# A change to a kernel

A Trainium2 kernel in Tile for eight cores. Each change is traced through the code before it is run; then its result is given, and at the end why.

## The inputs

From the reference program:

~~~python
D_MODEL = 1024
BATCH = 1
SEQ = 512
DEPTH = 2
HEAD_DIM = 64
GRID_W = 64
NEG_INF = -1e30
MLA_HEADS = 4
MLA_NOPE = 64
MLA_ROPE = 32
MLA_V = 64
Q_LORA = 256
KV_LORA = 128
ROPE_THETA = 10000.0
Q_BLOCK = 128
SWA_HEADS = 4
SWA_KV_HEADS = 2
SWA_HALF = 128
NA_HEADS = 4
NA_KH_MAX = 8
NA_KW = 16
DIL_CONFIGS = ((128, 1), (512, 4), (2048, 16))
DIL_GROUPS = 3
DIL_HEADS = 4
T5_BUCKETS = 32
T5_MAX_DIST = 1024
T5_HEADS = SWA_HEADS + DIL_GROUPS * DIL_HEADS
N_BRANCH = 4
BRANCH_W = 256
D_FF = 4 * D_MODEL
PLE_DIM = 256
SPLIT_WIDTHS = (Q_LORA, KV_LORA, MLA_ROPE,
                SWA_HEADS * HEAD_DIM, SWA_KV_HEADS * HEAD_DIM, SWA_KV_HEADS * HEAD_DIM,
                3 * NA_HEADS * HEAD_DIM, 3 * DIL_GROUPS * DIL_HEADS * HEAD_DIM,
                N_BRANCH * D_MODEL)
IN_COLS = sum(SPLIT_WIDTHS)
kernel_name = 'hybrid_gated_parallel_encoder'
_drawn_inputs = setup_float32
def setup_float32(seed: int = 0) -> dict:
    key = jax.random.key(0)
    ks = jax.random.split(key, 22)
    beta = (8 * DEPTH) ** -0.25
    def nrm(k, shape, scale):
        return jax.random.normal(k, shape, jnp.float32) * scale
    L = DEPTH
    return {
        'x': nrm(ks[0], (BATCH, SEQ, D_MODEL), 1.0),
        'p': nrm(ks[1], (DEPTH, BATCH, SEQ, PLE_DIM), 1.0),
        'ln_emb_g': 1.0 + nrm(ks[2], (D_MODEL,), 0.02),
        'ln_emb_b': nrm(ks[3], (D_MODEL,), 0.02),
        'rel_bias': nrm(ks[4], (T5_BUCKETS, T5_HEADS), 0.2),
        'w_in': nrm(ks[5], (L, D_MODEL, IN_COLS), D_MODEL ** -0.5),
        'mla_q_norm': 1.0 + nrm(ks[6], (L, Q_LORA), 0.02),
        'mla_w_uq': nrm(ks[7], (L, Q_LORA, MLA_HEADS * (MLA_NOPE + MLA_ROPE)), Q_LORA ** -0.5),
        'mla_kv_norm': 1.0 + nrm(ks[8], (L, KV_LORA), 0.02),
        'mla_w_ukv': nrm(ks[9], (L, KV_LORA, MLA_HEADS * (MLA_NOPE + MLA_V)), KV_LORA ** -0.5),
        'swa_sink': nrm(ks[10], (L, SWA_HEADS), 1.0),
        'na_rpb': nrm(ks[11], (L, NA_HEADS, 2 * NA_KH_MAX - 1, 2 * NA_KW - 1), 0.2),
        'w_branch': nrm(ks[12], (L, N_BRANCH, BRANCH_W, D_MODEL), BRANCH_W ** -0.5),
        'w_out': nrm(ks[13], (L, D_MODEL, D_MODEL), beta * D_MODEL ** -0.5),
        'ln1_g': 1.0 + nrm(ks[14], (L, D_MODEL), 0.02),
        'ln1_b': nrm(ks[15], (L, D_MODEL), 0.02),
        'w_ff1': nrm(ks[16], (L, D_MODEL, D_FF), beta * D_MODEL ** -0.5),
        'w_ff2': nrm(ks[17], (L, D_FF, D_MODEL), beta * D_FF ** -0.5),
        'w_ple': nrm(ks[18], (L, PLE_DIM, D_MODEL), beta * PLE_DIM ** -0.5),
        'w_ple_gate': nrm(ks[19], (L, D_MODEL, D_MODEL), D_MODEL ** -0.5),
        'ln2_g': 1.0 + nrm(ks[20], (L, D_MODEL), 0.02),
        'ln2_b': nrm(ks[21], (L, D_MODEL), 0.02),
    }
def setup_float32(seed=0):
    import zlib
    import numpy as np
    out = dict(_drawn_inputs(seed))
    spreads = {}
    factors = {'ln_emb_g': 2.865,
     'ln_emb_b': 2.749,
     'rel_bias': 8.0,
     'mla_q_norm': 8.0,
     'mla_kv_norm': 8.0,
     'swa_sink': 64.0,
     'na_rpb': 7.831}
    for name, (base, spread) in spreads.items():
        noise = np.random.default_rng([zlib.crc32(name.encode()), seed]).standard_normal(out[name].shape)
        drawn = base * np.exp(spread * noise) if base else spread * noise
        out[name] = jnp.asarray(drawn.astype(out[name].dtype))
    for name, factor in factors.items():
        out[name] = (out[name] * factor).astype(out[name].dtype)
    return out
def setup_inputs():
    return {k: jnp.asarray(v).astype(jnp.bfloat16) for k, v in setup_float32(0).items()}
~~~

## The kernel

This version passes the check below. Parts that the changes do not touch are left out, as marked.

~~~python
import numpy as np
from concourse import bass, mybir
BF = mybir.dt.bfloat16
F32 = mybir.dt.float32
F16 = mybir.dt.float16
ALU = mybir.AluOpType
ACT = mybir.ActivationFunctionType
AX = mybir.AxisListType
G8 = [list(range(8))]
C8 = ("core_a", "core_b", "hbm")
ALPHA = 4.0 ** 0.25
NEG = -1e30
def input_shard_spec():
    return {
        "x": (None, C8, None),
        "w_branch": (None, None, None, C8),
        "w_ff1": (None, None, C8),
        "w_ff2": (None, C8, None),
        "w_ple": (None, None, C8),
        "w_ple_gate": (None, None, C8),
    }
def _bf16(a):
    import ml_dtypes
    return np.ascontiguousarray(a).astype(ml_dtypes.bfloat16)
def _bucket(rel):
    n = np.abs(rel)
    big = 8 + (np.log(np.maximum(n, 1).astype(np.float32) / np.float32(8)) / np.float32(np.log(128.0)) * np.float32(8)).astype(np.int32)
    big = np.minimum(big, 15)
    return np.where(rel > 0, 16, 0) + np.where(n < 8, n, big)
def _tables():
# ... lines 31 to 50 left out
    st = np.clip(c - 8, 0, 48)
    okc = (c[None, :] >= st[:, None]) & (c[None, :] < st[:, None] + 16)
    nm = np.where(okc, 0.0, NEG)
    na = np.zeros((2, 128, 512), np.float32)
    na[0] = np.tile(nm, (2, 8))
# ... lines 56 to 71 left out
    rt = np.zeros((2, 128, 512), np.float32)
# ... lines 73 to 80 left out
def kernel(tc, ins, outs):
# ... lines 82 to 85 left out
    na_d = nc.inline_tensor(_bf16(na_np), name="tbl_na")
    fl_d = nc.inline_tensor(fl_np, name="tbl_fl")
    cs_d = nc.inline_tensor(np.ascontiguousarray(cs_np.astype(np.float32)), name="tbl_cs")
    rt_d = nc.inline_tensor(rt_np, name="tbl_rt")
# ... lines 90 to 95 left out
    eye_d = nc.inline_tensor(_bf16(eye_np), name="tbl_eye")
    tq_d = nc.dram_tensor("toep", [8, 1024], BF)
    pid = nc.sync.partition_id()
    par = nc.sync.snap(pid % 2)
# ... lines 100 to 102 left out
    def B(v, lo, hi):
        return v.with_bounds(min_val=lo, max_val=hi)
    def sel(a, b):
        return nc.sync.snap(B(a + par * B(b - a, -8000, 8000), 0, 7900))
# ... lines 107 to 117 left out
    with contextlib.ExitStack() as es:
        cp = es.enter_context(tc.sbuf_pool(name="const", bufs=1))
        wp = es.enter_context(tc.sbuf_pool(name="wts", bufs=1))
        ap = es.enter_context(tc.sbuf_pool(name="acts", bufs=1))
        tp = es.enter_context(tc.sbuf_pool(name="tmp", bufs=2))
        pp = es.enter_context(tc.psum_pool(name="ps", bufs=1))
        def psum(tag, shape=(128, 512), dt=F32):
            return pp.tile(list(shape), dt, tag=tag, name=tag, bufs={"m": 2, "s": 3, "o": 2, "g": 1}[tag])
        dma = nc.sync.dma_start
        adma = nc.scalar.dma_start
        es.enter_context(tc.manual_schedule(engines={mybir.EngineType.PE}))
        V, S, T = nc.vector, nc.scalar, nc.tensor
        SYNC = mybir.DependencyInfo(mybir.DependencyClass.Sync, mybir.DependencyReason.DATA)
        def ldma(out, in_, after=None):
            d = nc.sync.dma_start(out=out, in_=in_)
            if after is not None:
                tc.add_manual_dep(d.ins, after.ins.name, SYNC, reason="hold the load back")
            return d
        def allgather(dst, src, pattern="R p f -> S p R f"):
            with tc.collective(replica_groups=G8, shared_outs=[dst], sems=1) as cc:
                (recv,) = cc.sems
                inc = cc.remote_dma_broadcast_einops(dst, src, remote_sem=recv, repeat=pattern)
                cc.wait_inc(recv, inc, acquire=[dst])
        def alltoall(dst, src, pattern="R p S f -> S p R f"):
            with tc.collective(replica_groups=G8, shared_outs=[dst], sems=1) as cc:
                (recv,) = cc.sems
                inc = cc.remote_dma_broadcast_einops(dst, src, remote_sem=recv, rearrange=pattern)
                cc.wait_inc(recv, inc, acquire=[dst])
        xt = ap.tile([64, 1024], BF, name="xt", tag="bigD")
        dma(xt[:], ins["x"][0, :, :])
        cst_b = cp.tile([128, 768], BF, name="cst_b")
        adma(cst_b[:, 0:256], eye_d[:, 0:256])
        I, J = cst_b[:, 0:128], cst_b[:, 128:256]
        mmask = cst_b[:, 256:768]
        lnrE = cp.tile([16, 128], BF, name="lnrE")
        for j, nm in enumerate(("ln_emb_g", "ln_emb_b")):
            adma(lnrE[8 * j : 8 * j + 8, :], ins[nm][:].rearrange("(a b) -> a b", b=128))
        lnr = cp.tile([64, 128], BF, name="lnr")
        for j, nm in enumerate(("ln1_g", "ln1_b", "ln2_g", "ln2_b")):
            adma(lnr[16 * j : 16 * j + 16, :], ins[nm][:, :].rearrange("l (a b) -> (l a) b", b=128))
        scr = cp.tile([128, 8], F32, name="scr")
        nc.gpsimd.memset(scr[:], 1.0)
        def warm(func, after=None):
            S.activation(scr[0:1, 0:1], scr[0:1, 1:2] if after is None else after, func, scale=0.0)
        warm(ACT.Sqrt)
        fl = cp.tile([128, 8], F32, name="fl")
        dma(fl[:], fl_d[bass.ds(pid, 1), :, :].rearrange("o p f -> (o p) f"))
        fA, fB, fB8, fS, penA, penB = (fl[:, i : i + 1] for i in range(6))
        mhalf = cp.tile([128, 1], F32, name="mhalf")
        nc.gpsimd.memset(mhalf[:], -0.5)
        ones = cp.tile([128, 128], BF, name="ones")
        nc.gpsimd.memset(ones[:], 1.0)
        onem = cp.tile([128, 128], BF, name="onem")
        nc.gpsimd.memset(onem[:], 1.0 / 1024)
        W = []
        for l in range(2):
# ... lines 174 to 177 left out
            ):
                w[nm] = wp.tile(shp, BF, name=f"w{nm}{l}")
            W.append(w)
        def wcols(l, off, n):
            return ins["w_in"][l, :, bass.ds(off, n)].rearrange("(k p) c -> p k c", p=128)
        def load_x(l, after=None):
            w = W[l]
            w["x"] = wp.tile([128, 8, 448], BF, name=f"wx{l}", tag="wx")
            ldma(w["x"][:, :, 0:416], ins["w_in"][l, :, 0:416].rearrange("(k p) c -> p k c", p=128), after)
            nc.gpsimd.tensor_copy(w["x"][:, :, 416:432], w["x"][:, :, 400:416])
            nc.gpsimd.tensor_copy(w["x"][:, :, 432:448], w["x"][:, :, 384:400])
        def load_proj(l, after=None, names=("q", "k", "qk0", "v")):
            w = W[l]
            for nm, n in (("qk0", 128), ("q", 128), ("k", 128), ("v", 192)):
                if nm not in names:
                    continue
                w[nm] = wp.tile([128, 8, n], BF, name=f"w{nm}{l}", tag=f"w{nm}")
            for nm, parts in (("q", ("q1", "q2")), ("k", ("k1", "k2")), ("qk0", ("q0", "k0")), ("v", ("v0", "v1", "v2"))):
                if nm not in names:
                    continue
                for j, o in enumerate(parts):
                    ldma(w[nm][:, :, j * 64 : j * 64 + 64], wcols(l, offs[o], 64), after)
        def load_mla(l, after=None):
            w = W[l]
            ldma(w["gq"][:], ins["mla_q_norm"][l, :].rearrange("(k p) -> p k", p=128), after)
            ldma(w["gkv"][:], ins["mla_kv_norm"][l, :].rearrange("(k p) -> p k", p=128), after)
            ldma(w["uq"][:, :, 0:96], ins["mla_w_uq"][l, :, bass.ds(hh * 96, 96)].rearrange("(k p) c -> p k c", p=128), after)
            nc.gpsimd.tensor_copy(w["uq"][:, :, 96:112], w["uq"][:, :, 80:96])
            nc.gpsimd.tensor_copy(w["uq"][:, :, 112:128], w["uq"][:, :, 64:80])
            ldma(w["ukv"][:], ins["mla_w_ukv"][l, :, bass.ds(hh * 128, 128)], after)
            nc.gpsimd.tensor_scalar(w["uq"][:], w["uq"][:], fA, None, op0=ALU.mult)
            nc.gpsimd.tensor_scalar(w["ukv"][:, 0:64], w["ukv"][:, 0:64], fA, None, op0=ALU.mult)
        def load_gates(l, after=None):
            W[l]["g"] = wp.tile([128, 8, 4, 128], BF, name=f"wg{l}", tag="wg")
            for n in range(4):
                ldma(W[l]["g"][:, :, n, :], wcols(l, pid * 128 + (4000 + 1024 * n), 128), after)
        def load_br(l, after=None):
            wb = ins["w_branch"]
            for n, (half, slot) in enumerate(((0, 0), (1, 0), (1, 1), (0, 2))):
                ldma(W[l]["br"][half * 64 : half * 64 + 64, slot, :, :], wb[l, n, :, :].rearrange("(h p) c -> p h c", p=64), after)
        def load_o(l, after=None):
            W[l]["o"] = wp.tile([128, 8, 1024], BF, name=f"wo{l}", tag="wo")
            for j in range(2):
                ldma(W[l]["o"][:, 4 * j : 4 * j + 4, :], ins["w_out"][l, 512 * j : 512 * j + 512, :].rearrange("(k p) c -> p k c", p=128), after)
        def load_ff(l, after1=None, after2=None):
            w = W[l]
            for nm, shp in (("f1", [128, 8, 512]), ("f2", [128, 4, 1024]), ("pg", [128, 8, 128])):
                w[nm] = wp.tile(shp, BF, name=f"w{nm}{l}", tag=f"w{nm}")
            ldma(w["f1"][:], ins["w_ff1"][l, :, :].rearrange("(k p) c -> p k c", p=128), after1)
            ldma(w["pg"][:], ins["w_ple_gate"][l, :, :].rearrange("(k p) c -> p k c", p=128), after1)
            ldma(w["f2"][:], ins["w_ff2"][l, :, :].rearrange("(k p) c -> p k c", p=128), after2 or after1)
        rb = cp.tile([99, 4], BF, name="rb")
        nc.gpsimd.memset(rb[0:96, :], 0.0)
        dma(rb[96:99, :], rb_d[96:99, :])
        oht = ap.tile([99, 1024], BF, name="oht", tag="bigB")
# ... lines 233 to 239 left out
        nr = ap.tile([2, 1024], BF, name="nr", tag="res")
        nc.gpsimd.memset(nr[:], NEG)
        with nc.allow_non_contiguous_dma(reason="small relative bias table"):
# ... lines 243 to 247 left out
        csown = cp.tile([128, 64], F32, name="csown")
        dma(csown[64:128, :], cs_d[:, bass.ds(pid * 64, 64)])
        load_mla(0)
        sk = cp.tile([128, 2], BF, name="sk")
# ... lines 252 to 254 left out
        sink = cp.tile([128, 2, 3], F32, name="sink")
        nc.gpsimd.memset(sink[:], NEG)
        load_proj(0, None, ("q", "k", "qk0"))
        selt = cp.tile([128, 384], BF, name="selt")
        dma(selt[:], sel_d[bass.ds(par, 1), :, :].rearrange("o p f -> (o p) f"))
        selq, selk, fBI = selt[:, 0:128], selt[:, 128:256], selt[:, 256:384]
        rt = cp.tile([128, 512], F32, name="rt")
        dma(rt[:], rt_d[bass.ds(par, 1), :, :].rearrange("o p f -> (o p) f"))
        nam = ap.tile([128, 512], BF, name="nam", tag="nam")
        dma(nam[:], na_d[bass.ds(par, 1), :, :].rearrange("o p f -> (o p) f"))
        def bc(t, n, m, inner):
            a = t.unsqueeze(2) if inner else t.unsqueeze(1)
            return a.to_broadcast([128, n, m])
        lncE = cp.tile([128, 16], F32, name="lncE")
        lnc = cp.tile([128, 64], F32, name="lnc")
        hall = ap.tile([128, 8, 512], F16, name="hall")
        hall4 = hall[:].rearrange("p k (r t) -> p k r t", t=64)
        def spin(n, rhs=None):
            d = psum("g")
            for _ in range(n):
                T.matmul(d[:], lhsT=J, rhs=mmask if rhs is None else rhs, start=True, stop=True)
        def layernorm(z, g, b, name, split=True, send=True, mid=None, warm_pe=True, post=None):
            zz = tp.tile([128, 512], BF, name="zz", bufs=1)
            S.activation(zz[:, 0:256], z[:, 0:256], ACT.Square)
            V.tensor_tensor(zz[:, 256:512], z[:, 256:512], z[:, 256:512], op=ALU.mult)
            st = psum("s")
            st2 = psum("s")
            for k in range(8):
                T.matmul(st[:, 0:64], lhsT=onem[:], rhs=z[:, k * 64 : k * 64 + 64], start=(k == 0), stop=(k == 7))
            for k in range(8):
                T.matmul(st2[:, 0:64], lhsT=onem[:], rhs=zz[:, k * 64 : k * 64 + 64], start=(k == 0), stop=(k == 7))
            if mid:
                mid()
            elif warm_pe:
                spin(8)
            mean = tp.tile([128, 64], F32, name="mean")
            V.tensor_copy(mean[:], st[:, 0:64])
            msq = tp.tile([128, 64], F32, name="msq")
            V.scalar_tensor_tensor(msq[:], st[:, 0:64], 1.0, mean[:], op0=ALU.mult, op1=ALU.mult)
            var = tp.tile([128, 64], F32, name="var")
            V.scalar_tensor_tensor(var[:], st2[:, 0:64], 1e-5, msq[:], op0=ALU.add, op1=ALU.subtract)
            rs = tp.tile([128, 64], F32, name="rs")
            V.tensor_scalar(var[:], var[:], 1e-5, None, op0=ALU.max)
            S.activation(rs[:], var[:], ACT.Sqrt)
            z3 = z[:].rearrange("p (k t) -> p k t", t=64)
            zc = tp.tile([128, 8, 64], F32, name="zc", bufs=1)
            V.tensor_tensor(zc[:], z3, bc(mean[:], 8, 64, False), op=ALU.subtract)
            V.reciprocal(rs[:], rs[:])
            V.tensor_tensor(zc[:, 5:8], zc[:, 5:8], bc(rs[:], 3, 64, False), op=ALU.mult)
            V.tensor_tensor(zc[:, 0:5], zc[:, 0:5], bc(rs[:], 5, 64, False), op=ALU.mult)
            h = ap.tile([128, 8, 64], F16, name=name, tag="h", bufs=2)
            KD = 5
            t_ = tp.tile([128, KD, 64], F32, name="lnt", bufs=1)
            lo = None
            u_ = h
            if split:
                u_ = tp.tile([128, 8, 64], F32, name="lnu", bufs=1)
            for k in range(KD, 8):
                S.activation(u_[:, k, :], zc[:, k, :], ACT.Identity, scale=g[:, k : k + 1], bias=b[:, k : k + 1])
            V.tensor_tensor(t_[:], zc[:, 0:KD], bc(g[:, 0:KD], KD, 64, True), op=ALU.mult)
            V.tensor_tensor(u_[:, 0:KD], t_[:], bc(b[:, 0:KD], KD, 64, True), op=ALU.add)
            if split:
                V.tensor_copy(h[:, 0:KD], u_[:, 0:KD])
                S.activation(h[:, KD:8], u_[:, KD:8], ACT.Copy)
                lo = tp.tile([128, 8, 64], F16, name="hlo", bufs=1)
                V.tensor_tensor(lo[:, 0:KD], u_[:, 0:KD], h[:, 0:KD], op=ALU.subtract)
                V.tensor_tensor(lo[:, KD:8], u_[:, KD:8], h[:, KD:8], op=ALU.subtract)
            hv = h[:].rearrange("p k t -> p (k t)")
            if send:
                allgather(hall4, h[:], "R p k t -> S p k R t")
            if post:
                spin(2, hv)
                post()
            elif not split and warm_pe:
                spin(10, hv)
            return hv, lo
        hk_ = []
        def toeplitz_rows():
            lnp = psum("s", [128, 16], BF)
            T.transpose(lnp[:, 0:16], lnrE[:, :], I[0:16, 0:16])
            V.tensor_copy(lncE[:], lnp[:, 0:16])
            trow = ap.tile([4, 1024], BF, name="trow", tag="bigC")
            for c in range(2):
                cs_ = slice(c * 512, c * 512 + 512)
                tps = psum("o")
                T.matmul(tps[0:4, :], lhsT=rb[:], rhs=oht[:, cs_], start=True, stop=True)
                S.activation(trow[:, cs_], tps[0:4, :], ACT.Copy)
                V.scalar_tensor_tensor(trow[0:2, cs_], nr[:, cs_], penB[0:2], tps[0:2, :], op0=ALU.add, op1=ALU.max)
            nc.gpsimd.dma_start(tq_d[0:4, :], trow[:, :])
            hank = ap.tile([128, 4, 896], BF, name="hank", tag="bigD")
            nc.gpsimd.dma_start(hank[:], bass.AP(tq_d, 0, [[1, 128], [1024, 4], [1, 896]]))
            hk_.append(hank)
        xps = psum("m", [128, 512], BF)
        for k in range(8):
            T.transpose(xps[:, k * 64 : k * 64 + 64], xt[:, k * 128 : k * 128 + 128], I[0:64, 0:64])
        zx = ap.tile([128, 512], BF, name="zx", tag="z")
        V.tensor_copy(zx[:], xps[:])
        with tc.high_priority():
            h, hlo = layernorm(zx, lncE[:, 0:8], lncE[:, 8:16], "hE", mid=toeplitz_rows)
        for l in range(2):
            V.tensor_scalar(sink[:, l, 1:2], sk[:, l : l + 1], fA, penB, op0=ALU.mult, op1=ALU.add)
        I16 = cp.tile([128, 128], F16, name="I16")
        nc.gpsimd.tensor_copy(I16[:], I)
        bias = [None] * 4
        def bias_table(u):
            hank = hk_[0]
            bt = cp.tile([128, 4, 512], BF, name=f"bias{u}")
            for i in range(4):
                bp = psum("oog"[i % 3])
                T.matmul(bp[:], lhsT=J, rhs=hank[:, (2, 3, 0, 1)[u], 384 - 128 * i : 896 - 128 * i], start=True, stop=(u < 2))
                if u >= 2:
                    T.matmul(bp[:], lhsT=I, rhs=nam[:], start=False, stop=True)
                if u == 1 and i % 2:
                    V.tensor_copy(bt[:, i, :], bp[:])
                else:
                    S.activation(bt[:, i, :], bp[:], ACT.Copy)
            bias[u] = bt
        q0h = ap.tile([128, 512], F16, name="q0h")
        q0l = ap.tile([128, 512], F16, name="q0l")
        k0h = ap.tile([128, 512], F16, name="k0h")
        k0l = ap.tile([128, 512], F16, name="k0l")
        q1p = ap.tile([128, 512], F16, name="q1p")
        q2p = ap.tile([128, 512], F16, name="q2p")
        vt = ap.tile([128, 4, 3, 65], F16, name="vt")
        xn = ap.tile([128, 4, 64], F32, name="xn")
        yn = ap.tile([128, 13, 64], F16, name="yn")
        mxb = ap.tile([128, 4, 128], F16, name="mxb")
        k1p = ap.tile([128, 512], F16, name="k1p")
        k2p = ap.tile([128, 512], F16, name="k2p")
        k0m = ap.tile([128, 512], F16, name="k0m")
        es_ = ap.tile([128, 4, 3], F32, name="es")
# ... lines 386 to 390 left out
        zer = cp.tile([128, 128], BF, name="zer")
        nc.gpsimd.memset(zer[:], 0.0)
        ms = ap.tile([128, 2, 64], F32, name="ms")
        yt1 = ap.tile([128, 512], F16, name="yt1")
        yt2 = ap.tile([128, 512], F16, name="yt2")
        mrecv = ap.tile([128, 8, 64], F16, name="mrecv")
        precv = ap.tile([128, 8, 64], F16, name="precv")
        pw = []
        pts = {}
        def ple_load(l, after):
            pts[l] = ap.tile([128, 4, 256], BF, name=f"pt{l}", tag="pt")
            ldma(pts[l][:], ins["p"][l, 0, :, :].rearrange("(i q) c -> q i c", q=128), after)
            ldma(W[l]["ple"][:], ins["w_ple"][l, :, :].rearrange("(k p) c -> p k c", p=128), after)
        def ple_table(l):
            pT = ap.tile([128, 2, 512], BF, name="pT", tag="ff")
            for k in range(2):
                ptp = psum("go"[k], [128, 512], BF)
                for i in range(4):
                    T.transpose(ptp[:, i * 128 : i * 128 + 128], pts[l][:, i, k * 128 : k * 128 + 128], I)
                if k:
                    V.tensor_copy(pT[:, k, :], ptp[:])
                else:
                    S.activation(pT[:, k, :], ptp[:], ACT.Copy)
            pwp = psum("o")
            for k in range(2):
                T.matmul(pwp[:], lhsT=W[l]["ple"][:, k, :], rhs=pT[:, k, :], start=(k == 0), stop=(k == 1))
            pwt = cp.tile([128, 512], F16, name=f"pw{l}")
            S.activation(pwt[:], pwp[:], ACT.Copy, scale=0.5)
            pw.append(pwt)
        for l in range(2):
            w = W[l]
            def hk(k):
                return hall[:, k, :]
            def htok(k, i):
                return hall[:, k, i * 128 : i * 128 + 128]
            with tc.high_priority():
# ... lines 427 to 433 left out
                csq = tp.tile([128, 192], BF, name="csq")
# ... lines 435 to 438 left out
                rka = tp.tile([128, 64], F32, name="rka")
                rkb = tp.tile([128, 64], F32, name="rkb")
# ... lines 441 to 446 left out
                msr = tp.tile([128, 2, 64], F32, name="msr", bufs=1)
                S.activation(msr[:], ms[:], ACT.Sqrt)
                warm(ACT.Exp, msr[0:1, 0, 0:1])
                V.reciprocal(msr[:], msr[:])
                gq = (w["gq"][:, 0:1], w["gq"][:, 1:2], w["gkv"][:])
                for c in range(3):
                    V.scalar_tensor_tensor(xn[:, c, :], cps[:, c * 64 : c * 64 + 64], gq[c], msr[:, c // 2, :], op0=ALU.mult, op1=ALU.mult)
                xg = tp.tile([128, 2, 4, 64], F16, name="xg", bufs=1)
                S.activation(xg[:, 0], xn[:], ACT.Copy)
                V.tensor_tensor(xg[:, 1], xn[:], xg[:, 0], op=ALU.subtract)
                xall = ap.tile([128, 8, 512], F16, name="xall", tag="bigA")
                allgather(xall[:].rearrange("p a (r t) -> p a r t", t=64), xg[:].rearrange("p e a t -> p (e a) t"), "R p a t -> S p a R t")
            tg = {}
            gps = {}
            def gate(n, k0=0, k1=8):
                if k0 == 0:
                    gps[n] = psum("g")
                gp = gps[n]
                for k in range(k0, k1):
                    T.matmul(gp[:], lhsT=w["g"][:, k, n, :], rhs=hk(k), start=(k == 0), stop=(k == 7))
                if k1 < 8:
                    return
                t = ap.tile([128, 512], F16, name=f"tg{n}")
                S.activation(t[:], gp[:], ACT.Tanh, scale=0.5)
                tg[n] = t
# ... lines 472 to 474 left out
            mx = tp.tile([128, 4, 3], F32, name="mx", bufs=1)
            def span(u, i):
                return (max(0, i - 1) * 128, min(4, i + 2) * 128) if u == 1 else (0, 512)
            def rowmax(u, blocks=range(4)):
                qt, kt_ = qk[u][0]
                for i in blocks:
                    a, b = span(u, i)
                    s_ = psum("s")
                    T.matmul(s_[:, a:b], lhsT=qt[krows[u], i * 128 : i * 128 + 128], rhs=kt_[krows[u], a:b], start=True, stop=True)
                    js = tp.tile([128, 512], BF, name="js")
                    V.tensor_tensor_reduce(js[:, a:b], s_[:, a:b], bias[bs[u]][:, i, a:b], 1.0, sink[:, l, u : u + 1], ALU.add, ALU.max, mx[:, i, 2 - u : 3 - u])
# ... lines 486 to 496 left out
            def qk0(k0, k1):
                for k in range(k0, k1):
                    r_ = T.matmul(xps[:], lhsT=w["qk0"][:, k, :], rhs=hk(k), start=(k == 0), stop=(k == 7))
                return r_
            xo = tp.tile([128, 512], F16, name="xo", bufs=1)
            if l == 0:
                xlast = qk0(0, 8)
                S.activation(xo[:], xps[:], ACT.Copy)
                lnp2 = psum("s", [128, 64], BF)
                T.transpose(lnp2[:], lnr[:, :], I[0:64, 0:64])
                V.tensor_copy(lnc[:], lnp2[:])
                bias_table(1)
                rowmax(1, (0, 1))
                bias_table(2)
                rowmax(1, (2, 3))
            else:
                qk0(0, 4)
                rowmax(1, (0, 1, 2))
                xlast = qk0(4, 8)
                S.activation(xo[:], xps[:], ACT.Copy)
                rowmax(1, (3,))
            if l == 0:
                load_proj(0, xlast, ("v",))
                ldma(cst_b[:, 256:768], eye_d[:, 256:768], xlast)
                load_gates(0, xlast)
                load_br(0, xlast)
                load_o(0, xlast)
                load_ff(0, xlast)
                ple_load(0, xlast)
            else:
                load_gates(1, xlast)
                load_o(1, xlast)
                load_ff(1, xlast)
                ple_load(1, xlast)
            rowmax(2, (0, 1))
            with tc.high_priority():
                uqp = psum("m")
                T.matmul(uqp[:], lhsT=selq, rhs=xo[:], start=True, stop=False)
                for n_, (e, k) in enumerate(((0, 0), (0, 1), (1, 0), (1, 1))):
                    T.matmul(uqp[:], lhsT=w["uq"][:, k, :], rhs=xall[:, 4 * e + k, :], start=False, stop=(n_ == 3))
# ... lines 537 to 540 left out
                qf = tp.tile([128, 512], F32, name="qf", bufs=1)
# ... lines 542 to 546 left out
            tl = tp.tile([128, 512], F16, name="tl", bufs=1)
            nc.gpsimd.tensor_copy(k0l[64:128, :], xall[64:128, 7, :])
            nc.gpsimd.tensor_copy(k0m[64:96, :], xall[64:96, 3, :])
            nc.gpsimd.tensor_tensor(q0l[0:64, :], qf[0:64, :], q0h[0:64, :], op=ALU.subtract)
            nc.gpsimd.tensor_tensor(tl[64:128, :], qf[64:128, :], q0h[64:128, :], op=ALU.subtract)
            rowmax(2, (2, 3))
            if l == 0:
                bias_table(0)
            vown = tp.tile([128, 4, 64], F16, name="vown", bufs=1)
            for i2 in range(2):
                vps = psum("o")
                for e in range(2):
                    for k in range(8):
                        vlast = T.matmul(vps[:, e * 192 : e * 192 + 192], lhsT=htok(k, 2 * i2 + e), rhs=w["v"][:, k, :], start=(k == 0), stop=(k == 7))
                vv = vps[:, 0:384].rearrange("p (e u c) -> p e u c", e=2, u=3)
                S.activation(vown[:, 2 * i2 : 2 * i2 + 2, :], vv[:, :, 0, :], ACT.Copy, scale=fB)
                S.activation(vt[:, 2 * i2 : 2 * i2 + 2, 1:3, 0:64], vv[:, :, 1:3, :], ACT.Copy)
                rowmax(0, (2 * i2, 2 * i2 + 1))
            if l == 0:
                load_x(1, vlast)
                load_proj(1, vlast)
                load_mla(1, vlast)
                load_br(1, vlast)
# ... lines 570 to 572 left out
            vx = tp.tile([128, 256], F16, name="vx", bufs=1)
            S.activation(vx[:], vup[:, 0:256], ACT.Copy, scale=fA)
            nc.gpsimd.tensor_tensor(vt[:, :, 0, 0:64], vx[:].rearrange("p (i c) -> p i c", i=4), vown[:], op=ALU.add)
            gate(0)
            if l == 0:
                bias_table(3)
            mb = tp.tile([128, 4], F32, name="mb")
            V.reduce_max(mb[:], mx[:], axis=AX.X)
            mt = tp.tile([128, 4, 3], F32, name="mt")
# ... lines 582 to 598 left out
            ah = ap.tile([128, 512], F32, name=f"ah{l}", tag="ah", bufs=2)
            nc.gpsimd.tensor_scalar(ah[:], h, ALPHA, None, op0=ALU.mult)
            PTa = ap.tile([128, 3, 4, 512], F16, name="PTa", tag="bigD")
            y2all = ap.tile([128, 8, 512], F16, name="y2all", tag="bigC")
            y1all = ap.tile([128, 8, 512], F16, name="y1all", tag="bigB")
# ... lines 604 to 606 left out
            def tiles(hf, j, u):
                return [i for i in (2 * hf, 2 * hf + 1) if u != 1 or abs(i - j) <= 1]
            def scores(hf, j, u):
                ti = tiles(hf, j, u)
                if not ti:
                    return
                jb = slice(j * 128, j * 128 + 128)
                a, b = ti[0] * 128, ti[-1] * 128 + 128
                s_ = psum("s")
                for n_, (qt, kt_) in enumerate(qk[u]):
                    T.matmul(s_[:, 0 : b - a], lhsT=kt_[:, jb], rhs=qt[:, a:b], start=(n_ == 0), stop=False)
                for i in ti:
                    T.matmul(s_[:, i * 128 - a : i * 128 - a + 128], lhsT=bias[bs[u]][:, i, jb], rhs=I, start=False, stop=(i == ti[-1]))
                S.activation(PTa[:, u, j, a:b], s_[:, 0 : b - a], ACT.Exp)
            def pv(hf, j):
                for i in (2 * hf, 2 * hf + 1):
                    for u in (1, 2, 0):
                        if i in tiles(hf, j, u):
                            T.matmul(opv[hf][:, i % 2, u, :], lhsT=PTa[:, u, j, i * 128 : i * 128 + 128], rhs=vt[:, j, u, :], start=False, stop=(j == 3 and i % 2 == 1 and u == 0))
            def normalise(hf):
                hs = slice(2 * hf, 2 * hf + 2)
                den = tp.tile([128, 2, 3], F32, name="den")
                V.tensor_tensor(den[:], opv[hf][:, :, :, 64], es_[:, hs, :], op=ALU.add)
                ds = tp.tile([128, 2], F32, name="ds")
                V.reduce_sum(ds[:], den[:], axis=AX.X)
                V.tensor_scalar(ds[:], ds[:], fB, None, op0=ALU.mult)
                f3 = tp.tile([128, 2, 3], F32, name="f3")
                V.scalar_tensor_tensor(f3[:], den[:], fA, ds[:].unsqueeze(2).to_broadcast([128, 2, 3]), op0=ALU.mult, op1=ALU.add)
                V.reciprocal(f3[:], f3[:])
                V.tensor_tensor(ynv[:, hs], opv[hf][:, :, :, 0:64], f3[:].unsqueeze(3).to_broadcast([128, 2, 3, 64]), op=ALU.mult)
# ... lines 637 to 656 left out
            for hf in range(2):
                o = psum("o")
                T.matmul(o[:, 0:390], lhsT=zer[:], rhs=mmask[:, 0:390], start=True, stop=False)
                opv[hf] = o[:, 0:390].rearrange("p (i u c) -> p i u c", i=2, u=3)
                for j in range(4):
                    scores(hf, j, 1)
                    scores(hf, j, 2)
                    if pend:
# ... lines 665 to 676 left out
            bps = {}
            def branch(hf, group, tags):
                for n, tg_ in zip(group, tags):
                    bps[n] = psum(tg_)
                for hd in range(4):
                    for n in group:
                        src, half, slot, odd = where[n]
                        rows = slice(half * 64, half * 64 + 64)
                        T.matmul(bps[n][:, 0:256], lhsT=w["br"][rows, slot, hd, :], rhs=src[rows, 2 * hd + odd, hf * 256 : hf * 256 + 256], start=(hd == 0), stop=(hd == 3))
            def gated(n, hf):
                gb = tp.tile([128, 256], F16, name="gb", bufs=3)
                V.scalar_tensor_tensor(gb[:], tg[n][:, hf * 256 : hf * 256 + 256], 1.0, bps[n][:, 0:256], op0=ALU.add, op1=ALU.mult)
                return gb
            def addto(x, y, o_):
                V.tensor_tensor(o_, x[:], y[:], op=ALU.add)
            acc = ap.tile([128, 512], F16, name="accf")
            def summed(a, b, o_=None):
                if o_ is None:
                    t = tp.tile([128, 256], F16, name="acc", bufs=2)
                    o_ = t[:]
                V.tensor_tensor(o_, a, b, op=ALU.add)
                return o_
            branch(0, (2, 3), "mm")
            a2 = gated(2, 0)[:]
            gate(1)
            branch(0, (1, 0), "ss")
            a2 = summed(a2, gated(1, 0)[:])
            a2 = summed(a2, gated(0, 0)[:])
            gate(3)
            summed(a2, gated(3, 0)[:], acc[:, 0:256])
            branch(1, (1, 0), "so")
            a2 = summed(gated(1, 1)[:], gated(0, 1)[:])
            branch(1, (2, 3), "mm")
            a2 = summed(a2, gated(2, 1)[:])
            summed(a2, gated(3, 1)[:], acc[:, 256:512])
            warm(ACT.Sqrt, acc[0:1, 0:1])
            alltoall(mrecv[:], acc[:].rearrange("p (s t) -> p s t", t=64))
            ple_table(l)
            spin(2, acc[:])
            z = ap.tile([128, 512], F16, name="z1", tag="z")
# ... lines 717 to 725 left out
            ah1 = ap.tile([128, 512], F32, name=f"ah1{l}", tag="ah", bufs=2)
            nc.gpsimd.tensor_scalar(ah1[:], h1, ALPHA, None, op0=ALU.mult)
            f = ap.tile([128, 4, 512], BF, name="ff")
            for c in range(4):
# ... lines 730 to 734 left out
                rl = tp.tile([128, 512], BF, name="rl")
                S.activation(rl[:], fp[:], ACT.Relu)
                V.tensor_tensor(f[:, c, :], rl[:], rl[:], op=ALU.mult)
            if l == 0:
                pass
# ... lines 740 to 742 left out
            pgt = tp.tile([128, 512], F16, name="pgt", bufs=1)
            S.activation(pgt[:], pgp[:], ACT.Tanh, scale=0.5)
            warm(ACT.Sqrt, pgt[0:1, 0:1])
            ple = tp.tile([128, 8, 64], F16, name="ple", bufs=1)
            V.scalar_tensor_tensor(ple[:].rearrange("p s t -> p (s t)"), pgt[:], 1.0, pw[l][:], op0=ALU.add, op1=ALU.mult)
            alltoall(precv[:], ple[:])
            res = ap.tile([128, 512], F32, name=f"res{l}", tag="res")
            nc.gpsimd.tensor_tensor(res[:], ah1[:], precv[:].rearrange("p k t -> p (k t)"), op=ALU.add)
            z2 = ap.tile([128, 512], F16, name="z2", tag="z")
            pieces = ((0, 4), (4, 6), (6, 8))
            frs = []
            for n_, (k0, k1) in enumerate(pieces):
                nk = k1 - k0
                fo = ap.tile([128, 8, nk, 64], F16, name=f"fo{n_}", tag=("bigA", "bigD", "ot")[n_])
# ... lines 757 to 765 left out
                frecv = ap.tile([128, 8, nk * 64], F16, name=f"frecv{n_}", tag=("bigB", "bigC", "pt")[n_])
# ... lines 767 to 775 left out
        oall = wp.tile([64, 2, 8, 512], BF, name="oall", tag="wo")
        ot = ap.tile([64, 2, 512], BF, name="ot")
# ... lines 778 to 793 left out
~~~

## The check

Each version is built for the chip and then run in the instruction-level simulator with its race detector on. The run must end, and the outputs must be finite and agree with the reference within bounds. A version can fail by a data race, a semaphore race, a deadlock, NaN or inf, wrong values, a read of memory that it has not written, or a refusal by the build. The simulator fills memory that was never written with NaN and refuses most reads of bytes that still belong to an earlier tile. Tile gives a tile its slot at its first write; tiles of one tag take their slots in the order in which the code first writes them, while other ready work may be reordered; a deadlock over slots is found when the kernel is built.

## Change 1, to the kernel above

~~~diff
--- before.py
+++ after.py
@@ -152,14 +152,12 @@
         lnrE = cp.tile([16, 128], BF, name="lnrE")
         for j, nm in enumerate(("ln_emb_g", "ln_emb_b")):
             adma(lnrE[8 * j : 8 * j + 8, :], ins[nm][:].rearrange("(a b) -> a b", b=128))
-        lnr = cp.tile([64, 128], BF, name="lnr")
-        for j, nm in enumerate(("ln1_g", "ln1_b", "ln2_g", "ln2_b")):
-            adma(lnr[16 * j : 16 * j + 16, :], ins[nm][:, :].rearrange("l (a b) -> (l a) b", b=128))
         scr = cp.tile([128, 8], F32, name="scr")
         nc.gpsimd.memset(scr[:], 1.0)
         def warm(func, after=None):
             S.activation(scr[0:1, 0:1], scr[0:1, 1:2] if after is None else after, func, scale=0.0)
         warm(ACT.Sqrt)
+        lnr = cp.tile([64, 128], BF, name="lnr")
         fl = cp.tile([128, 8], F32, name="fl")
         dma(fl[:], fl_d[bass.ds(pid, 1), :, :].rearrange("o p f -> (o p) f"))
         fA, fB, fB8, fS, penA, penB = (fl[:, i : i + 1] for i in range(6))
@@ -255,13 +253,13 @@
         sink = cp.tile([128, 2, 3], F32, name="sink")
         nc.gpsimd.memset(sink[:], NEG)
         load_proj(0, None, ("q", "k", "qk0"))
+        for j, nm in enumerate(("ln1_g", "ln1_b", "ln2_g", "ln2_b")):
+            dma(lnr[16 * j : 16 * j + 16, :], ins[nm][:, :].rearrange("l (a b) -> (l a) b", b=128))
         selt = cp.tile([128, 384], BF, name="selt")
         dma(selt[:], sel_d[bass.ds(par, 1), :, :].rearrange("o p f -> (o p) f"))
         selq, selk, fBI = selt[:, 0:128], selt[:, 128:256], selt[:, 256:384]
         rt = cp.tile([128, 512], F32, name="rt")
-        dma(rt[:], rt_d[bass.ds(par, 1), :, :].rearrange("o p f -> (o p) f"))
         nam = ap.tile([128, 512], BF, name="nam", tag="nam")
-        dma(nam[:], na_d[bass.ds(par, 1), :, :].rearrange("o p f -> (o p) f"))
         def bc(t, n, m, inner):
             a = t.unsqueeze(2) if inner else t.unsqueeze(1)
             return a.to_broadcast([128, n, m])
@@ -287,18 +285,17 @@
                 mid()
             elif warm_pe:
                 spin(8)
-            mean = tp.tile([128, 64], F32, name="mean")
-            V.tensor_copy(mean[:], st[:, 0:64])
             msq = tp.tile([128, 64], F32, name="msq")
-            V.scalar_tensor_tensor(msq[:], st[:, 0:64], 1.0, mean[:], op0=ALU.mult, op1=ALU.mult)
+            S.activation(msq[:], st[:, 0:64], ACT.Square)
             var = tp.tile([128, 64], F32, name="var")
             V.scalar_tensor_tensor(var[:], st2[:, 0:64], 1e-5, msq[:], op0=ALU.add, op1=ALU.subtract)
             rs = tp.tile([128, 64], F32, name="rs")
-            V.tensor_scalar(var[:], var[:], 1e-5, None, op0=ALU.max)
+            vi = V.tensor_scalar(var[:], var[:], 1e-5, None, op0=ALU.max)
             S.activation(rs[:], var[:], ACT.Sqrt)
             z3 = z[:].rearrange("p (k t) -> p k t", t=64)
             zc = tp.tile([128, 8, 64], F32, name="zc", bufs=1)
-            V.tensor_tensor(zc[:], z3, bc(mean[:], 8, 64, False), op=ALU.subtract)
+            zi = V.tensor_tensor(zc[:], z3, bc(st[:, 0:64], 8, 64, False), op=ALU.subtract)
+            tc.add_manual_dep(zi.ins, vi.ins.name, SYNC, reason="variance first")
             V.reciprocal(rs[:], rs[:])
             V.tensor_tensor(zc[:, 5:8], zc[:, 5:8], bc(rs[:], 3, 64, False), op=ALU.mult)
             V.tensor_tensor(zc[:, 0:5], zc[:, 0:5], bc(rs[:], 5, 64, False), op=ALU.mult)
@@ -329,10 +326,11 @@
                 spin(10, hv)
             return hv, lo
         hk_ = []
-        def toeplitz_rows():
+        def ln_rows():
             lnp = psum("s", [128, 16], BF)
             T.transpose(lnp[:, 0:16], lnrE[:, :], I[0:16, 0:16])
             V.tensor_copy(lncE[:], lnp[:, 0:16])
+        def toeplitz_rows():
             trow = ap.tile([4, 1024], BF, name="trow", tag="bigC")
             for c in range(2):
                 cs_ = slice(c * 512, c * 512 + 512)
@@ -341,7 +339,7 @@
                 S.activation(trow[:, cs_], tps[0:4, :], ACT.Copy)
                 V.scalar_tensor_tensor(trow[0:2, cs_], nr[:, cs_], penB[0:2], tps[0:2, :], op0=ALU.add, op1=ALU.max)
             nc.gpsimd.dma_start(tq_d[0:4, :], trow[:, :])
-            hank = ap.tile([128, 4, 896], BF, name="hank", tag="bigD")
+            hank = ap.tile([128, 4, 896], BF, name="hank", tag="bigC")
             nc.gpsimd.dma_start(hank[:], bass.AP(tq_d, 0, [[1, 128], [1024, 4], [1, 896]]))
             hk_.append(hank)
         xps = psum("m", [128, 512], BF)
@@ -350,25 +348,30 @@
         zx = ap.tile([128, 512], BF, name="zx", tag="z")
         V.tensor_copy(zx[:], xps[:])
         with tc.high_priority():
-            h, hlo = layernorm(zx, lncE[:, 0:8], lncE[:, 8:16], "hE", mid=toeplitz_rows)
+            h, hlo = layernorm(zx, lncE[:, 0:8], lncE[:, 8:16], "hE", mid=ln_rows)
+        toeplitz_rows()
         for l in range(2):
             V.tensor_scalar(sink[:, l, 1:2], sk[:, l : l + 1], fA, penB, op0=ALU.mult, op1=ALU.add)
         I16 = cp.tile([128, 128], F16, name="I16")
         nc.gpsimd.tensor_copy(I16[:], I)
         bias = [None] * 4
-        def bias_table(u):
+        def bias_table(u, tags="oog"):
             hank = hk_[0]
             bt = cp.tile([128, 4, 512], BF, name=f"bias{u}")
             for i in range(4):
-                bp = psum("oog"[i % 3])
+                bp = psum(tags[i % len(tags)])
                 T.matmul(bp[:], lhsT=J, rhs=hank[:, (2, 3, 0, 1)[u], 384 - 128 * i : 896 - 128 * i], start=True, stop=(u < 2))
                 if u >= 2:
                     T.matmul(bp[:], lhsT=I, rhs=nam[:], start=False, stop=True)
-                if u == 1 and i % 2:
+                if u == 3 or (u == 1 and i % 2):
                     V.tensor_copy(bt[:, i, :], bp[:])
                 else:
                     S.activation(bt[:, i, :], bp[:], ACT.Copy)
+                yield
             bias[u] = bt
+        def run(g):
+            for _ in g:
+                pass
         q0h = ap.tile([128, 512], F16, name="q0h")
         q0l = ap.tile([128, 512], F16, name="q0l")
         k0h = ap.tile([128, 512], F16, name="k0h")
@@ -407,10 +410,7 @@
                 ptp = psum("go"[k], [128, 512], BF)
                 for i in range(4):
                     T.transpose(ptp[:, i * 128 : i * 128 + 128], pts[l][:, i, k * 128 : k * 128 + 128], I)
-                if k:
-                    V.tensor_copy(pT[:, k, :], ptp[:])
-                else:
-                    S.activation(pT[:, k, :], ptp[:], ACT.Copy)
+                S.activation(pT[:, k, :], ptp[:], ACT.Copy)
             pwp = psum("o")
             for k in range(2):
                 T.matmul(pwp[:], lhsT=W[l]["ple"][:, k, :], rhs=pT[:, k, :], start=(k == 0), stop=(k == 1))
@@ -447,10 +447,11 @@
                 msr = tp.tile([128, 2, 64], F32, name="msr", bufs=1)
                 S.activation(msr[:], ms[:], ACT.Sqrt)
                 warm(ACT.Exp, msr[0:1, 0, 0:1])
-                V.reciprocal(msr[:], msr[:])
+                msi = tp.tile([128, 2, 64], F32, name="msi", bufs=1)
+                V.reciprocal(msi[:], msr[:])
                 gq = (w["gq"][:, 0:1], w["gq"][:, 1:2], w["gkv"][:])
                 for c in range(3):
-                    V.scalar_tensor_tensor(xn[:, c, :], cps[:, c * 64 : c * 64 + 64], gq[c], msr[:, c // 2, :], op0=ALU.mult, op1=ALU.mult)
+                    V.scalar_tensor_tensor(xn[:, c, :], cps[:, c * 64 : c * 64 + 64], gq[c], msi[:, c // 2, :], op0=ALU.mult, op1=ALU.mult)
                 xg = tp.tile([128, 2, 4, 64], F16, name="xg", bufs=1)
                 S.activation(xg[:, 0], xn[:], ACT.Copy)
                 V.tensor_tensor(xg[:, 1], xn[:], xg[:, 0], op=ALU.subtract)
@@ -505,9 +506,9 @@
                 lnp2 = psum("s", [128, 64], BF)
                 T.transpose(lnp2[:], lnr[:, :], I[0:64, 0:64])
                 V.tensor_copy(lnc[:], lnp2[:])
-                bias_table(1)
+                run(bias_table(1))
                 rowmax(1, (0, 1))
-                bias_table(2)
+                run(bias_table(2))
                 rowmax(1, (2, 3))
             else:
                 qk0(0, 4)
@@ -516,6 +517,8 @@
                 S.activation(xo[:], xps[:], ACT.Copy)
                 rowmax(1, (3,))
             if l == 0:
+                ldma(nam[:], na_d[bass.ds(par, 1), :, :].rearrange("o p f -> (o p) f"), xlast)
+                ldma(rt[:], rt_d[bass.ds(par, 1), :, :].rearrange("o p f -> (o p) f"), xlast)
                 load_proj(0, xlast, ("v",))
                 ldma(cst_b[:, 256:768], eye_d[:, 256:768], xlast)
                 load_gates(0, xlast)
@@ -528,7 +531,6 @@
                 load_o(1, xlast)
                 load_ff(1, xlast)
                 ple_load(1, xlast)
-            rowmax(2, (0, 1))
             with tc.high_priority():
                 uqp = psum("m")
                 T.matmul(uqp[:], lhsT=selq, rhs=xo[:], start=True, stop=False)
@@ -549,24 +551,20 @@
             nc.gpsimd.tensor_copy(k0m[64:96, :], xall[64:96, 3, :])
             nc.gpsimd.tensor_tensor(q0l[0:64, :], qf[0:64, :], q0h[0:64, :], op=ALU.subtract)
             nc.gpsimd.tensor_tensor(tl[64:128, :], qf[64:128, :], q0h[64:128, :], op=ALU.subtract)
+            rowmax(2, (0, 1))
+            if l == 0:
+                run(bias_table(0))
             rowmax(2, (2, 3))
-            if l == 0:
-                bias_table(0)
             vown = tp.tile([128, 4, 64], F16, name="vown", bufs=1)
             for i2 in range(2):
                 vps = psum("o")
                 for e in range(2):
                     for k in range(8):
-                        vlast = T.matmul(vps[:, e * 192 : e * 192 + 192], lhsT=htok(k, 2 * i2 + e), rhs=w["v"][:, k, :], start=(k == 0), stop=(k == 7))
+                        T.matmul(vps[:, e * 192 : e * 192 + 192], lhsT=htok(k, 2 * i2 + e), rhs=w["v"][:, k, :], start=(k == 0), stop=(k == 7))
+                    rowmax(0, ((0, 1), (2,), (3,), ())[2 * i2 + e])
                 vv = vps[:, 0:384].rearrange("p (e u c) -> p e u c", e=2, u=3)
                 S.activation(vown[:, 2 * i2 : 2 * i2 + 2, :], vv[:, :, 0, :], ACT.Copy, scale=fB)
                 S.activation(vt[:, 2 * i2 : 2 * i2 + 2, 1:3, 0:64], vv[:, :, 1:3, :], ACT.Copy)
-                rowmax(0, (2 * i2, 2 * i2 + 1))
-            if l == 0:
-                load_x(1, vlast)
-                load_proj(1, vlast)
-                load_mla(1, vlast)
-                load_br(1, vlast)
             vup = psum("g")
             for i in range(4):
                 T.matmul(vup[:, i * 64 : i * 64 + 64], lhsT=xall[:, 2, i * 128 : i * 128 + 128], rhs=w["ukv"][:, 64:128], start=True, stop=True)
@@ -574,8 +572,6 @@
             S.activation(vx[:], vup[:, 0:256], ACT.Copy, scale=fA)
             nc.gpsimd.tensor_tensor(vt[:, :, 0, 0:64], vx[:].rearrange("p (i c) -> p i c", i=4), vown[:], op=ALU.add)
             gate(0)
-            if l == 0:
-                bias_table(3)
             mb = tp.tile([128, 4], F32, name="mb")
             V.reduce_max(mb[:], mx[:], axis=AX.X)
             mt = tp.tile([128, 4, 3], F32, name="mt")
@@ -654,6 +650,7 @@
                     cc.wait_inc(r2, i2_, acquire=[y2all[64:128, :, hc]])
                     cc.wait_inc(r1, i1_, acquire=[y1all[:, :, hc]])
             pend = None
+            late = bias_table(3, "g") if l == 0 else iter(())
             for hf in range(2):
                 o = psum("o")
                 T.matmul(o[:, 0:390], lhsT=zer[:], rhs=mmask[:, 0:390], start=True, stop=False)
@@ -661,6 +658,8 @@
                 for j in range(4):
                     scores(hf, j, 1)
                     scores(hf, j, 2)
+                    if (hf, j) != (0, 0):
+                        next(late, None)
                     if pend:
                         pv(*pend)
                         if pend == (0, 3):
@@ -692,23 +691,25 @@
             acc = ap.tile([128, 512], F16, name="accf")
             def summed(a, b, o_=None):
                 if o_ is None:
-                    t = tp.tile([128, 256], F16, name="acc", bufs=2)
+                    t = tp.tile([128, 256], F16, name="acc", bufs=3)
                     o_ = t[:]
                 V.tensor_tensor(o_, a, b, op=ALU.add)
                 return o_
+            gate(3)
             branch(0, (2, 3), "mm")
-            a2 = gated(2, 0)[:]
+            a0 = gated(2, 0)[:]
+            a0 = summed(a0, gated(3, 0)[:])
             gate(1)
-            branch(0, (1, 0), "ss")
-            a2 = summed(a2, gated(1, 0)[:])
-            a2 = summed(a2, gated(0, 0)[:])
-            gate(3)
-            summed(a2, gated(3, 0)[:], acc[:, 0:256])
-            branch(1, (1, 0), "so")
-            a2 = summed(gated(1, 1)[:], gated(0, 1)[:])
+            branch(0, (0, 1), "ss")
+            a0 = summed(a0, gated(0, 0)[:])
+            b1 = gated(1, 0)
             branch(1, (2, 3), "mm")
-            a2 = summed(a2, gated(2, 1)[:])
-            summed(a2, gated(3, 1)[:], acc[:, 256:512])
+            a1 = gated(2, 1)[:]
+            summed(a0, b1[:], acc[:, 0:256])
+            a1 = summed(a1, gated(3, 1)[:])
+            branch(1, (0, 1), "so")
+            a1 = summed(a1, gated(0, 1)[:])
+            summed(a1, gated(1, 1)[:], acc[:, 256:512])
             warm(ACT.Sqrt, acc[0:1, 0:1])
             alltoall(mrecv[:], acc[:].rearrange("p (s t) -> p s t", t=64))
             ple_table(l)
@@ -736,7 +737,10 @@
                 S.activation(rl[:], fp[:], ACT.Relu)
                 V.tensor_tensor(f[:, c, :], rl[:], rl[:], op=ALU.mult)
             if l == 0:
-                pass
+                load_x(1, ff_first)
+                load_proj(1, ff_first)
+                load_mla(1, ff_first)
+                load_br(1, ff_first)
             pgp = psum("g")
             for k in range(8):
                 T.matmul(pgp[:], lhsT=w["pg"][:, k, :], rhs=hk(k), start=(k == 0), stop=(k == 7))
~~~

### Trace

1. The hunks, in diff order.
- `lnr`: its four loads move from the `adma` queue near the top to `dma` after `load_proj(0, ...)`.
- `rt` and `nam`: their `dma` lines beside the tile declarations go.
- `layernorm`: `mean` goes; ScalarE squares `st`; `zc` reads `st` through a broadcast; a Sync dep runs from `vi` to `zi`.
- `ln_rows` is split from `toeplitz_rows`; `hank` moves from tag bigD to bigC; `toeplitz_rows()` is called after the layernorm.
- `bias_table` becomes a generator with `tags`, and `run` drains it.
- `ple_table`: both copies go to ScalarE. The reciprocal gets a new tile `msi`.
- `nam` and `rt`: `ldma(..., xlast)` is added after the l == 0 / else block that holds the bias tables.
- `rowmax(2, ...)`, `bias_table(0)` and `rowmax(0, ...)` move; the layer-1 loads move from `vlast` to `ff_first`.
- `bias_table(3)` becomes `late` on tag "g", stepped inside the score loop.
- Gates and branches are reordered, and "acc" gets bufs=3.

2. `lnr`. First read: `T.transpose(lnp2[:], lnr[:, :], I[0:64, 0:64])` at l == 0, after the `xps` projection. The writes cover rows 0:16, 16:32, 32:48 and 48:64 under the same name, and stand earlier in the code. All 64 rows are written before the transpose.

3. `layernorm`. Is the operand legal? `zi` takes `z3` from SBUF and `st` from PSUM, so one PSUM tensor input; the Trainium skill's PSUM page allows at most one for VectorE. `S.activation(msq[:], st[:, 0:64], ACT.Square)` reads PSUM fp32 and writes SBUF. ScalarE and VectorE both read st's bank, but `var` needs `msq`, `vi` needs `var`, and `zi` waits for `vi`, so the reads are ordered. The dep goes forward on one engine, with no cycle. `msq` is still the square of the mean.

4. PSUM tag "s" in the first layernorm: `st`, `st2` and `lnp` are three tiles in 3 slots. `st` is now held until `zi`, which needs only `st`, `st2` and `zx`. No later "s" tile feeds `zi`, so no wait closes on itself.

5. `hank` on bigC, with one slot in `ap`. `trow` holds it first; its last read is `nc.gpsimd.dma_start(tq_d[0:4, :], trow[:, :])`. The write of `hank` reads `tq_d`, and so must follow that DMA anyway. Size: 4*896*2 = 7168 bytes, below `y2all` at 8*512*2 = 8192, so the tag does not grow.

6. Can `y2all`, the next bigC tile, be written before `hank` is finished with? `hank` is last read by `late`. `next(late, None)` is skipped at (0,0), then runs at (0,1), (0,2), (0,3) and (1,0), which trace blocks i = 0, 1, 2, 3; the call at (1,1) sets `bias[3]`. `pend == (0, 3)` comes up at (1,0), after that trip's `next`, so all four matmuls are traced by then. The body of exchange is left out; the slot rule puts y2all's write after hank's readers, and those readers do not need `y2all`. `bs` is left out too, so where `bias[3]` is used cannot be seen.

7. Tag "g" has one slot. Before the loop `gate(0)` ends with a Tanh read; each `late` block ends with `V.tensor_copy(bt[:, i, :], bp[:])`, which frees the bank for the next. No `late` step needs a later gate.

8. `nam`. Who writes it before the first read? The line `dma(nam[:], na_d[...])` near the top is removed. The only write left in the printed lines is `ldma(nam[:], na_d[bass.ds(par, 1), :, :]..., xlast)`. Above it, at l == 0, stand `run(bias_table(1))`, `rowmax(1, (0, 1))`, `run(bias_table(2))` and `rowmax(1, (2, 3))`.

For u = 1 the test `if u >= 2` is false, so `nam` is not touched. For u = 2 it is true, and every trip i = 0, 1, 2, 3 issues `T.matmul(bp[:], lhsT=I, rhs=nam[:], start=False, stop=True)`. `run` drains the generator at once, so these four reads are traced before the load. Only `bias_table(3)` falls after it.

9. Could an order still save the read? Dependencies follow the order in which accesses are traced: the load comes after the matmuls, so it is a write after a read and is held behind them, not ahead. PE is on a manual schedule, so the matmuls keep their place. `after=xlast` does not bring the load forward: `xlast` is a matmul traced before these. `nam` is the only tile named in tag "nam" in the printed lines, so no other write under that name fills it. All 128 x 512 elements are unwritten when PE streams them, which the simulator holds as NaN. The products would go on into `bias[2]`.

10. `rt` moved in the same way. The visible lines show no read of it before the new load; lines 427 to 446 and 537 to 546 are left out, so its reader cannot be fixed. `mmask` keeps its load; the first layernorm has `mid`, so its `spin(8)` is not called.

11. The v projection: `vps` on "o" stays held while `rowmax(0, ((0, 1), (2,), (3,), ())[2 * i2 + e])` uses "s" banks. Blocks 0, 1, 2 and 3 are each covered once. `bias_table(0)` is drained ahead of this, so its "o" tiles precede `vps`. Different banks keep the groups apart.

12. Branches. "gb" has 3 slots: (2,0), (3,0), (0,0), then (1,0) in slot 0 after its sum. (2,1) takes slot 1, (3,1) slot 2, and (0,1) slot 0 after `summed(a0, b1[:], acc[:, 0:256])`, which stands earlier. "acc" has 3 slots and four temporaries; the fourth takes slot 0, whose `a0` was consumed two sums before. `gate(3)` and `gate(1)` precede their `gated` uses, and `gate(0)` ran earlier.

13. The layer-1 loads name `ff_first`, whose definition is not printed; lines 730 to 734 are left out, and nothing is concluded from that. The loads still precede the l = 1 reads. `msi` is written whole before its three reads.

14. Weighing. The steps on layernorm, `hank`, the branch slots and the PSUM tags close. Step 8 does not: the second matmul of `bias_table(2)` reads `nam` before its only write, on every schedule and on all cores. NaN in `bias[2]` would be the consequence, and the read itself comes first. The forecast is a read of memory never written.

Verdict before the run: it reads memory that it has not written, or goes out of bounds (chance of passing: 3 in 100).

### Result

The version read memory that it had not written, or went out of bounds.

~~~text
concourse.bass_interp.WorkerFailure: Worker process crashed during simulation: 1 (exit code 1), 2 (exit code 1), 3 (exit code 1), 5 (exit code 1), 6 (exit code 1), 7 (exit code 1), 8 (exit code 1)
Worker 1 raised RuntimeError: Attempt to read data for sbuf tensor nam_191 (id: 39) accessed memory that's uninitialized
(The other workers' errors are in this exception's `raised`, and on stderr.)
~~~

## Trying a fix

Step 8 found this: the message's uninitialized `nam_191` is the `nam` tile, read by `run(bias_table(2))` before its only printed load. A repair must trace that load ahead of `run(bias_table(2))`; placed after `xlast` exists, it stays held back. The reader of `rt` likely follows its load.

~~~diff
--- before.py
+++ after.py
@@ -507,4 +507,5 @@
                 T.transpose(lnp2[:], lnr[:, :], I[0:64, 0:64])
                 V.tensor_copy(lnc[:], lnp2[:])
+                ldma(nam[:], na_d[bass.ds(par, 1), :, :].rearrange("o p f -> (o p) f"), xlast)
                 run(bias_table(1))
                 rowmax(1, (0, 1))
@@ -518,5 +519,4 @@
                 rowmax(1, (3,))
             if l == 0:
-                ldma(nam[:], na_d[bass.ds(par, 1), :, :].rearrange("o p f -> (o p) f"), xlast)
                 ldma(rt[:], rt_d[bass.ds(par, 1), :, :].rearrange("o p f -> (o p) f"), xlast)
                 load_proj(0, xlast, ("v",))
~~~

The load now fills all of `nam` before the four matmuls of `bias_table(2)`, which wait for it. Its added dependency is on `xlast`, an earlier matmul, so no cycle arises; no tile or slot is added. The hidden risks are an early reader of `rt`, the unprinted `ff_first`, and a use of `bias[3]` before `late` ends. The arrangement of the tables makes the last unlikely, so a pass is expected. Chance of passing: 87 in 100.

The patched version passed the check.

The pass confirms that tracing the `nam` load ahead of the tables cures the fault in the simulator; the patched version was not run on a chip. The load stays behind `xlast`, and gives up only its place after the two tables. A line directly before `run(bias_table(2))` would also stand ahead of the first read. The forecast's view of `bias[3]` guessed at the left-out `bs`, as the cause did, with "likely", at the reader of `rt`. The pass found no fault in either, but tested no hunk alone.

## Why change 1 failed

The deciding rule is that Tile takes dependencies from code order: a load written after its readers is ordered behind them, not ahead. Before the change, the `dma` line beside the declaration of `nam` stood ahead of every table and protected these reads.

The result on a chip would be at risk too: the matmul would add whatever bytes lie in that slot to `bias[2]`, which `rowmax(2, ...)` likely reads through `bias[bs[u]]`; the line that sets `bs` is left out.

The trace in hindsight. The forecast of the trace was right. Step 8 decided it, and step 9 rightly had the later load held behind the reads.

One count in step 12 is false: the first "acc" temporary is consumed by the sum that makes the second, which stands three sums before the fourth temporary is written, not two (the sum into `acc[:, 0:256]` and the one with `gated(3, 1)` lie between). The conclusion of step 12 holds, since that read still stands earlier. The sentence of step 8 that only `bias_table(3)` falls after the load holds only for the tables that read `nam`: `run(bias_table(0))` also stands after it, but with u = 0 it does not read `nam`.

Step 6 (exchange, `bs`), step 10 (the reader of `rt`) and step 13 (`ff_first`) rested on left-out lines, and each said so. The patched version keeps the `layernorm`, `hank`, branch and `late` changes, so its pass settles for the simulator the doubts of steps 3 to 7 and 11 to 13. It also leaves the load of `rt` after the two tables, so the doubt of step 10 is settled there too. The trace named no second fault.

To carry over. When a load is moved later, find the first read of that tile in code order, running any generator that is drained on the spot, and check that the load's new line still stands before it.
